# A change to a kernel

A Trainium2 kernel in raw Bass for eight cores. Each change is traced through the code before it is run; then its result is given, and at the end why.

## The inputs

From the reference program:

~~~python
D_MODEL = 2048
BATCH = 8
SEQ = 2048
DEPTH = 4
CHUNK = 64
QBLK = 128
EPS = 1e-6
A_HEADS = 8
A_NOPE = 128
A_ROPE = 64
A_VDIM = 128
A_QLORA = 512
A_KVLORA = 256
ROPE_THETA = 10000.0
B_HEADS = 8
B_HDIM = 128
B_PREV = 8
B_BAND = (B_PREV + 1) * CHUNK
REL_CLIP = 128
SG_WIDTH = D_MODEL
SG_GROUPS = 8
SG_LEN = 128
A_WIDTH = A_HEADS * A_VDIM
B_WIDTH = B_HEADS * B_HDIM
AB_WIDTH = A_WIDTH + B_WIDTH
AB_IN = A_QLORA + A_KVLORA + A_ROPE + 3 * B_WIDTH + AB_WIDTH
N_EVEN = (DEPTH + 1) // 2
N_ODD = DEPTH // 2
kernel_name = "hybrid_mla_bandattn_gmlp_sandwich_adaln"
def setup_inputs(seed: int = 0) -> dict:
    key = jax.random.key(seed)
    ks = jax.random.split(key, 20)
    f32 = jnp.float32
    nrm = lambda k, shp, s: jax.random.normal(k, shp, f32) * s
    return {
        "x": nrm(ks[0], (BATCH, SEQ, D_MODEL), 1.0),
        "c": nrm(ks[1], (BATCH, D_MODEL), 1.0),
        "w_mod": nrm(ks[2], (DEPTH, D_MODEL, 3 * D_MODEL), 0.5 * D_MODEL ** -0.5),
        "b_mod": nrm(ks[3], (DEPTH, 3 * D_MODEL), 0.01),
        "g_pre": 1.0 + nrm(ks[4], (DEPTH, D_MODEL), 0.05),
        "g_post": 1.0 + nrm(ks[5], (DEPTH, D_MODEL), 0.05),
        "ab_w_in": nrm(ks[6], (N_EVEN, D_MODEL, AB_IN), D_MODEL ** -0.5),
        "a_g_q": 1.0 + nrm(ks[7], (N_EVEN, A_QLORA), 0.05),
        "a_w_uq": nrm(ks[8], (N_EVEN, A_QLORA, A_HEADS * (A_NOPE + A_ROPE)), A_QLORA ** -0.5),
        "a_g_kv": 1.0 + nrm(ks[9], (N_EVEN, A_KVLORA), 0.05),
        "a_w_ukv": nrm(ks[10], (N_EVEN, A_KVLORA, A_HEADS * (A_NOPE + A_VDIM)), A_KVLORA ** -0.5),
        "b_rel_bias": nrm(ks[11], (N_EVEN, B_HEADS, 2 * REL_CLIP + 1), 0.5),
        "ab_w_out": nrm(ks[12], (N_EVEN, AB_WIDTH, D_MODEL), AB_WIDTH ** -0.5),
        "sg_w_in": nrm(ks[13], (N_ODD, D_MODEL, 3 * SG_WIDTH), D_MODEL ** -0.5),
        "sg_ln_g": 1.0 + nrm(ks[14], (N_ODD, SG_WIDTH), 0.05),
        "sg_ln_b": nrm(ks[15], (N_ODD, SG_WIDTH), 0.01),
        "sg_w_s": nrm(ks[16], (N_ODD, SG_GROUPS, SG_LEN, SG_LEN), 0.5 * SG_LEN ** -0.5),
        "sg_b_s": 1.0 + nrm(ks[17], (N_ODD, SG_GROUPS, SG_LEN), 0.05),
        "sg_w_out": nrm(ks[18], (N_ODD, SG_WIDTH, D_MODEL), SG_WIDTH ** -0.5),
    }
~~~

## The kernel

This version passes the check below. Parts that the changes do not touch are left out, as marked.

~~~python
import numpy as np
from contextlib import ExitStack
import concourse.bass as bass
import concourse.mybir as mybir
from concourse.bass_utils import run_bass_kernel_spmd
F32 = mybir.dt.float32
BF16 = mybir.dt.bfloat16
AF = mybir.ActivationFunctionType
ALU = mybir.AluOpType
S = 2048
D = 2048
DEPTH = 4
# ... lines 13 to 27 left out
        self.pr = {}
# ... lines 29 to 34 left out
class Prog:
    NS = 16
    def __init__(self, nc, es):
        self.nc = nc
        self.sem = {e: es.enter_context(nc.semaphore("s_" + e)) for e in CE}
# ... lines 40 to 74 left out
    def op(self, eng, fn, r=(), w=(), wp=(), sig=True, dma=False):
# ... lines 76 to 79 left out
        wp = [u for t in wp for u in (t, *t.al)]
# ... lines 81 to 108 left out
        for t in wp:
            _merge(waits, t.r)
            if not t.closed:
                _merge(waits, t.pr)
        if eng == "pe":
            waits.pop("pe", None)
        elif xs:
# ... lines 116 to 127 left out
            else:
                waits.pop(eng, None)
# ... lines 130 to 161 left out
        self.stream[eng].append((waits, fn, inc))
# ... lines 163 to 174 left out
def build(depth=DEPTH):
# ... lines 176 to 181 left out
    x_in = din("x", [S, D])
# ... lines 183 to 200 left out
    sg_w_out = din("sg_w_out", [2, D, D])
# ... lines 202 to 204 left out
    XS = [dscr("XA", [S, D], F32), dscr("XB", [S, D], F32)]
# ... lines 206 to 208 left out
    with es:
        def sb(name, shape, dt):
            return es.enter_context(nc.sbuf_tensor(name, list(shape), dt))
        RG = [sb("RG0", [128, 32800], BF16), sb("RG1", [128, 32800], BF16)]
        G = [RG[r][:, 0:32768].rearrange("p (k t) -> p k t", t=2048) for r in range(2)]
        W = sb("W", [128, 16384], BF16)
        R = sb("R", [128, 11 * 2048 + 32], BF16)
# ... lines 216 to 218 left out
        st = sb("st", [128, 64], F32)
# ... lines 220 to 223 left out
        GT = [[[Tok("G%d_%d_%d" % (r, k, t)) for t in range(16)] for k in range(16)] for r in range(2)]
# ... lines 225 to 228 left out
        PS_t = [Tok("PS%d" % i, psum=True) for i in range(8)]
# ... lines 230 to 233 left out
        X_t = {id(XS[0]): [Tok("XA%d" % i) for i in range(16)], id(XS[1]): [Tok("XB%d" % i) for i in range(16)],
               id(out): [Tok("out%d" % i) for i in range(16)], id(x_in): [Tok("xin%d" % i) for i in range(16)]}
        MR_t = [[Tok("MR%d_%d" % (l, k)) for k in range(3)] for l in range(4)]
        VR_t = [Tok("VR%d" % i) for i in range(16)]
        def gt(r, ks, ts_):
            return [GT[r][k][t] for k in ks for t in ts_]
        T16 = range(16)
        def Rb(a, n):
            x = 32 if a >= 24 else 0
            assert a >= 24 or a + n <= 24
            return R[:, a * 512 + x:(a + n) * 512 + x]
        def Rf(a, n):
            return Rb(a, n).bitcast(F32)
        def RT(a, n):
            ks = []
            for k in range(a, a + n):
                if 16 <= k < 24:
                    ks += V_t[(k - 16) * 1024 // 1032:((k - 15) * 1024 - 1) // 1032 + 1]
                else:
                    ks.append(Rt[k])
            return list(dict.fromkeys(ks))
        def Wb(a, n):
            return W[:, a * 512:(a + n) * 512]
        def Wf(a, n):
            return Wb(a, n).bitcast(F32)
        def WT(a, n):
            return Wt[a:a + n]
        def bank(b):
            return PS[:, b * 512:(b + 1) * 512]
        def mm(o, lhsT, rhs, start, stop, r, w, sig, skip=False):
            if skip:
                P.op("pe", lambda e: e.matmul(o, lhsT, rhs, start=start, stop=stop, skip_group_check=True), r=r, w=w, sig=sig)
            else:
                P.op("pe", lambda e: e.matmul(o, lhsT, rhs, start=start, stop=stop), r=r, w=w, sig=sig)
        def act(o, i, func, r, w=(), wp=(), bias=None, scale=None, accum=None):
            kw = {}
            if bias is not None:
                kw["bias"] = bias
            if scale is not None:
                kw["scale"] = scale
            if accum is not None:
                kw["accum_out"] = accum
            P.op("act", lambda e: e.activation(out=o, in_=i, func=func, **kw), r=r, w=w, wp=wp)
# ... lines 277 to 281 left out
        def stt(eng, o, i0, sc, i1, op0, op1, r, w=(), wp=()):
            P.op(eng, lambda e: e.scalar_tensor_tensor(o, i0, sc, i1, op0, op1), r=r, w=w, wp=wp)
        def tt(eng, o, i0, i1, op, r, w=(), wp=()):
            P.op(eng, lambda e: e.tensor_tensor(o, i0, i1, op), r=r, w=w, wp=wp)
# ... lines 286 to 289 left out
        def mset(eng, o, val, w=(), wp=()):
            P.op(eng, lambda e: e.memset(o, val), w=w, wp=wp)
        def dma(q, o, i, r=(), w=(), wp=()):
            P.op(q, lambda e: e.dma_start(out=o, in_=i), r=r, w=w, wp=wp, dma=True)
        def dmaT(o, i, r=(), w=(), wp=()):
            P.op("sp", lambda e: e.dma_start_transpose(out=o, in_=i), r=r, w=w, wp=wp, dma=True)
# ... lines 296 to 304 left out
        def tile(t):
            return slice(t * 128, (t + 1) * 128)
        def rstd_of(c, s_, n, k=0):
# ... lines 308 to 310 left out
        def wload(view, src, toks):
            dma("pool", view, src.rearrange("(k p) c -> p k c", p=128), w=toks)
# ... lines 313 to 316 left out
        def mod_mm(l, k, s, buf, toks, b, gtile, gtoks):
# ... lines 318 to 320 left out
                dma("sp", gtile, strip_rows(b_mod[l, k * 2048:(k + 1) * 2048]), w=gtoks)
# ... lines 322 to 334 left out
                    dma("sp", gtile, strip_rows(g_pre[l] if k == 1 else g_post[l]), w=gtoks)
            if s == 7:
# ... lines 337 to 339 left out
                elif k == 2:
                    tt("dve", gtile, acc[:], gtile, ALU.mult, r=[acc_t] + gtoks, w=gtoks)
                elif gtile is not None:
                    cp("dve", gtile, acc[:], r=[acc_t], w=gtoks)
                dma("sp", MODROW[l, k].rearrange("(j c) -> j c", c=512), res[0:128:32, :], r=rest, w=[MR_t[l][k]])
        def rep_row(v):
            return v.unsqueeze(0).to_broadcast([128, v.shape[0]])
        def consts():
            dma("sp", ccol_t[:], ccol[:, :], wp=[c_t])
            dma("sp", crep_t[:], crep[:, :], wp=[c_t])
# ... lines 350 to 360 stand in the diff
        def load_ab(l):
            dma("sp", Rf(A_KB, 8), rep_row(MODROW[l, 1]), r=[MR_t[l][1]], w=RT(A_KB, 8))
# ... lines 363 to 391 stand in the diff
            loadx(0)
            dma("sp", Rf(0, 8), rep_row(MODROW[l, 2]), r=[MR_t[l][2]], w=RT(0, 8))
            loadx(1)
            loadx(2)
            if not last:
                load_ab(l + 1)
            for t in range(16):
# ... lines 399 to 405 stand in the diff
                        loadx(t + 3)
                else:
                    if t >= 1:
                        chain_b(t - 1)
                        if t + 2 < 16:
# ... lines 411 to 420 stand in the diff
        def load_lowrank_rest(i):
            wload(Wb(0, 10).rearrange("p (k c) -> p k c", c=320), ab_w_in[i, :, 512:832], WT(0, 10))
            for kc in range(4):
                dma("pool", Wb(12 + kc, 1).rearrange("p (h c) -> p h c", c=64),
                    a_w_uq[i, kc * 128:(kc + 1) * 128, :].rearrange("p (h c) -> p h c", c=192)[:, :, 128:192], w=WT(12 + kc, 1))
        def cq_tile(t, hr, yr, wcq, wcqt, late=None):
            b = nb()
# ... lines 428 to 434 stand in the diff
            act(sg, bank(b), AF.Square, r=[PS_t[b]], w=s_ + sgt, accum=st[:, c:c + 1])
            rs = rstd_of(c, s_, 512)
            stt("dve", sg, bank(b), rs, Wf(28, 2), ALU.mult, ALU.mult, r=[PS_t[b]] + s_ + WT(28, 2), w=sgt)
            def put():
                dmaT(G[yr][:, 12:16, tile(t)], sg, r=sgt, w=gt(yr, range(12, 16), [t]))
            if late is not None and t >= 12:
                late.append(put)
            else:
                put()
        def ckv_pass(hr, yr):
# ... lines 445 to 456 stand in the diff
                b = nb()
                for kc in range(16):
# ... lines 459 to 465 stand in the diff
                kr = bank(b)[:, 256:320]
                act(tmp, bank(b)[:, 0:256], AF.Square, r=[PS_t[b]], w=s_ + tmt, accum=st[:, c:c + 1])
                rs = rstd_of(c, s_, 256)
# ... lines 469 to 484 stand in the diff
                pv = bank(b).rearrange("p (h c) -> p h c", c=64)
                tt("dve", m1.rearrange("p (h c) -> p h c", c=64), pv, RC[:, cs].unsqueeze(1).to_broadcast([128, 8, 64]), ALU.mult,
                   r=[PS_t[b]] + RT(0, 4), w=m1t)
                pw = bank(b).rearrange("p (h a c) -> p h a c", a=2, c=32)[:, :, ::-1, :]
# ... lines 489 to 526 stand in the diff
            def ldtb(m):
                a = 24 + 2 * (m % 2)
                v = Rf(a, 2)[:, 0:384]
                dma("sp", v, tb43[i, m], w=RT(a, 2))
                ts("dve", v, v, crep_t[:, i * 8 + m:i * 8 + m + 1], 128.0 ** 0.5, ALU.subtract, ALU.mult, r=RT(a, 2) + [c_t], w=RT(a, 2))
# ... lines 532 to 537 stand in the diff
                while k < len(later):
                    if pred(later[k]):
                        later.pop(k)[2]()
                    else:
                        k += 1
            def falloc():
                b = (fb["last"] + 1) % 2
                if fb["busy"] == b:
# ... lines 546 to 549 left out
            def tick():
                for e in later:
                    e[0] -= 1
                flush(lambda e: e[0] <= 0)
# ... lines 554 to 558 left out
            def group(items, done):
                st_ = {}
                fs = []
# ... lines 562 to 574 left out
            def proj(nkc, wv, wt, rhs, tg, done):
                def one(kc):
                    def f(b, last):
                        rv, rt = rhs(kc, tg)
                        mm(bank(b), wv[:, kc, :], rv, kc == 0, last, r=wt + rt, w=[PS_t[b]], sig=last)
                    return f
                return group([(one(kc), 1.0) for kc in range(nkc)], done)
            def rhs_h(kc, tg):
                return H[:, kc, tg * 512:(tg + 1) * 512], gt(hr, [kc], range(4 * tg, 4 * tg + 4))
# ... lines 584 to 592 stand in the diff
                a = 16 + 8 * (n % 2) if n < 8 else 16 + 4 * (n % 2)
                wv = Wb(a, 4).rearrange("p (k c) -> p k c", c=128)
                items = []
                for j in range(4):
                    for kc in range(16):
                        def f(b, last, t=4 * tg + j, j=j, kc=kc):
                            mm(bank(b)[:, j * 128:(j + 1) * 128], H[:, kc, tile(t)], wv[:, kc, :], kc == 0, kc == 15,
                               r=gt(hr, [kc], [t]) + WT(a, 4), w=[PS_t[b]], sig=last)
                        items.append((f, 0.26))
                def done(b):
                    ta = 36 + 2 * (gk["k"] % 2)
# ... lines 604 to 611 stand in the diff
            def kbuf(n):
                return 8 + 4 * (n % 2)
            def vbuf(n):
                p = n % 2
                if n >= 8 and (n - 8) % 4 < 2:
                    c0 = 14 * 2048 + 2064 * p
                    lin = gt(yr, [14, 15], T16) + [GX_t[yr]]
# ... lines 619 to 622 left out
                c0 = 8192 + 2064 * p
                return R[:, c0:c0 + 2064].rearrange("p (t d) -> p t d", d=129), lambda t: [V_t[4 * p + t // 4]]
            def twos(n):
                vv, vt = vbuf(n)
                mset("dve", vv[:, :, 128:129], 2.0, w=list(dict.fromkeys(x for t in T16 for x in vt(t))))
            def qk_fill(n, which, tg):
                a = qbuf(n) if which == "q" else kbuf(n)
                if n < 8:
                    wa = 16 + 8 * (n % 2)
                    if which == "q":
                        wv, wt, nkc, rhs = Wb(wa + 4, 1).rearrange("p (k c) -> p k c", c=128), WT(wa + 4, 1), 4, rhs_cq
                    else:
                        wv, wt, nkc, rhs = Wb(wa + 5, 1).rearrange("p (k c) -> p k c", c=256)[:, :, 0:128], WT(wa + 5, 1), 2, rhs_ckv
                else:
                    wa = 4 * (n % 2) + (0 if which == "q" else 8)
                    wv, wt, nkc, rhs = Wb(wa, 4).rearrange("p (k c) -> p k c", c=128), WT(wa, 4), 16, rhs_h
                eng = "dve"
                def done(b):
                    evac(eng, Rb(a, 4)[:, tgs(tg)], b, slice(0, 512), RT(a + tg, 1))
                return proj(nkc, wv, wt, rhs, tg, done)
            def va_fill(n, tg):
                wa = 16 + 8 * (n % 2)
                wv = Wb(wa + 5, 1).rearrange("p (k c) -> p k c", c=256)[:, :, 128:256]
                vv, vt = vbuf(n)
                items = []
                for j in range(4):
# ... lines 649 to 658 stand in the diff
                    cp("dve", vv[:, 4 * tg:4 * tg + 4, 0:128], bank(b).rearrange("p (t d) -> p t d", d=128), r=[PS_t[b]], wp=[V_t[4 * (n % 2) + tg]])
                return group(items, done)
            def vb_fill(p, t2):
                wv = Wb(24, 8).rearrange("p (k c) -> p k c", c=256)
                items = []
                for j in range(2):
                    for kc in range(16):
                        def f(b, last, j=j, kc=kc):
                            t = 2 * t2 + j
                            mm(bank(b)[:, j * 256:(j + 1) * 256], H[:, kc, tile(t)], wv[:, kc, :], kc == 0, kc == 15,
                               r=gt(hr, [kc], [t]) + WT(24, 8), w=[PS_t[b]], sig=last)
                        items.append((f, 0.55))
                def done(b):
                    for x in range(2):
# ... lines 673 to 676 left out
                        if x == 0:
                            act(o, i_, AF.Copy, r=[PS_t[b]], wp=w)
# ... lines 679 to 716 stand in the diff
            mq = list(mods)
            mstate = {"load": 0, "mm": 0}
            n_a = max(0, len(mq) - 8)
            assert all(e[1] for e in mq[:n_a]) and not any(e[1] for e in mq[n_a:])
            cur = [-1]
            def mbuf(k):
                if k < n_a:
                    a = 8 * (k % 2)
                    return Wb(a, 8), WT(a, 8)
# ... lines 726 to 741 left out
            def head_tiles(n, g):
                tiles = []
                if n < 8:
                    for kt in range(4 * g + 4):
                        c0 = 0 if kt < 4 * g else (kt - 4 * g) * 128
# ... lines 747 to 766 left out
            def s_stage(x):
                n, g, idx, nt, (kt, c0, c1, kind) = jobs[x]
                b = SB + x % 3
                pt, ptt = ptb(x)
                ps = bank(b)[:, c0:c1]
# ... lines 772 to 802 left out
            def pv_stage(x):
                n, g, idx, nt, (kt, c0, c1, kind) = jobs[x]
                pt, ptt = ptb(x)
                vv, vt = vbuf(n)
                for j in range(c0 // 128, c1 // 128):
                    b = obank(n, g, j // 2)
                    o = bank(b)[:, (j % 2) * 129:(j % 2) * 129 + 129]
                    last = idx == qlast[n, g, j]
                    mm(o, pt[:, j * 128:(j + 1) * 128], vv[:, kt, :], idx == 0 and j % 2 == 0, last, r=vt(kt) + ptt, w=[PS_t[b]],
                       sig=last or j == c1 // 128 - 1, skip=True)
                    if last:
# ... lines 814 to 819 stand in the diff
                rec, rt = st2[:, 2 * k:2 * k + 2], [st2_t[k]]
                sa = 40 + (4 * n + g) % 4
                sv, svt = Rb(sa, 1), RT(sa, 1)
# ... lines 823 to 836 stand in the diff
                        m_mm()
                        if mstate["load"] < n_a:
                            m_load()
                elif len(mq) and 7 <= n <= 10:
                    third = n_head[n] // 3
                    done = mstate["mm"] - n_a - 2 * (n - 7)
                    if mstate["load"] == mstate["mm"] and (done == 0 or done == 1 and hj >= third + 6):
# ... lines 844 to 849 stand in the diff
            for k in range(min(2, n_a)):
# ... lines 851 to 864 stand in the diff
            for x in range(nj + LA):
# ... lines 866 to 907 stand in the diff
            wload(Wb(a, 16).rearrange("p (k c) -> p k c", c=512), sg_w_in[i, :, 2048 + cg * 512:2048 + (cg + 1) * 512], WT(a, 16))
        def odd_layer(i, l, hr, mods, next_wcq):
            yr = 1 - hr
            H, Y = G[hr], G[yr]
            w_in = sg_w_in[i]
            BST = Rf(6, 2)
            bst_t = [RT(6, 1), RT(7, 1)]
            E = Rf(32, 8).rearrange("p (c i) -> p c i", i=128)
# ... lines 916 to 922 left out
            lt = RT(7, 1)
            tk = {"tmp": 0, "stage": 0}
            def tmpb():
                k = 2 * (tk["tmp"] % 3)
                tk["tmp"] += 1
                return Rf(k, 2), RT(k, 2)
            def setup(part):
# ... lines 930 to 936 stand in the diff
                mset("dve", raw[0:64, :, 64:128], 0.0, wp=rawt)
# ... lines 938 to 945 stand in the diff
                        fc = half * 8 + j
                        g = fc // 2
                        stt("dve", E[:, fc, :], bank(b)[:, (g % 4) * 128:(g % 4 + 1) * 128], lnb[:, fc:fc + 1], bsr[:, g * 128:(g + 1) * 128],
                            ALU.mult, ALU.add, r=[PS_t[b]] + lt + bsrt, wp=Et)
            bank_st = [Tok("bst%d" % t) for t in range(16)]
            def v_tile(cg, t):
                b = nb()
                a = 16 * (cg % 2)
                wv = Wb(a, 16).rearrange("p (k c) -> p k c", c=512)
                for kc in range(16):
                    mm(bank(b), H[:, kc, tile(t)], wv[:, kc, :], kc == 0, kc == 15, r=gt(hr, [kc], [t]) + WT(a, 16), w=[PS_t[b]], sig=(kc == 15))
                s_, stt_ = tmpb()
                act(s_, bank(b), AF.Copy, r=[PS_t[b]], w=stt_)
                dma("sp", VR[tile(t), cg * 512:(cg + 1) * 512], s_, r=stt_, wp=[VR_t[t]])
# ... lines 960 to 970 left out
            def v_load(t):
                a = 8 + 8 * (t % 2)
                dma("sp", Rf(a, 8), VR[tile(t), :], r=[VR_t[t]], w=RT(a, 8))
# ... lines 974 to 979 left out
            def mix(t):
                va = 24 + 4 * (t % 2)
                for q in range(4):
# ... lines 983 to 989 left out
                    tmp = None
# ... lines 991 to 1055 left out
            for p in range(12):
                nm = per[p] if mq else 0
                state["pl"] = 0
                for k in range(min(nm, 2)):
                    m_load(p)
                if not nm and p < 11:
                    next_weights(p)
                steps = 16 if p < 4 else 8
# ... lines 1064 to 1070 stand in the diff
                        todo -= 1
                        if todo == 0 and p < 11:
# ... lines 1073 to 1092 stand in the diff
                            unit(2 * pr + s % 2, s // 2)
                            if s == 0:
# ... lines 1095 to 1111 stand in the diff
                    todo -= 1
                    if todo == 0 and p < 11:
                        next_weights(p)
        def startup():
            hr, yr = 0, 1
            consts()
# ... lines 1118 to 1131 stand in the diff
                loadx(t)
            load_lowrank_rows(0)
            for k in range(16):
                mod_mm(*mq[k], *mbuf(k), nb(), Wf(24, 2), WT(24, 2))
                if k == 7:
                    dma("sp", Rf(A_KB, 8), rep_row(MODROW[0, 1]), r=[MR_t[0][1]], w=RT(A_KB, 8))
# ... lines 1138 to 1143 left out
            HTS = [(Rb(24, 4), RT(24, 4)), (Wb(16, 4), WT(16, 4)), (Wb(20, 4), WT(20, 4))]
            sc = set()
            def scale(t):
# ... lines 1147 to 1149 left out
                x, xt = xs[t]
                ht, htt = HTS[t % 3]
# ... lines 1152 to 1154 left out
            for t in range(19):
                if t < 16:
                    x, xt = xs[t]
                    ht, htt = HTS[t % 3]
# ... lines 1159 to 1166 left out
        def whole():
            startup()
            Xcur = x_in
            hr = 0
            for l in range(depth):
                yr = 1 - hr
                i = l // 2
                last = l + 1 == depth
                Xnext = out if last else XS[(l + 1) % 2]
                if l % 2 == 0:
# ... lines 1177 to 1183 left out
                    if l:
                        late = []
                        for t in range(16):
                            cq_tile(t, hr, yr, G[yr][:, :, 1536:2048], lambda kc: gt(yr, [kc], range(12, 16)), late)
                        for f in late:
                            f()
                        dma("sp", Rf(0, 4), ropec[:, :], w=RT(0, 4))
                        dma("sp", Rf(4, 4), ropes[:, :], w=RT(4, 4))
                    def wo(cg, n):
                        return G[hr][:, n, cg * 512:(cg + 1) * 512], gt(hr, [n], range(4 * cg, 4 * cg + 4))
# ... lines 1194 to 1200 stand in the diff
                    if not last:
                        def nw(r):
                            wload(G[r][:, :, 1536:2048], ab_w_in[i + 1, :, 0:512], gt(r, T16, range(12, 16)))
                    odd_layer(i, l, hr, mods, nw)
# ... lines 1205 to 1214 stand in the diff
                Xcur = Xnext
        whole()
        fin_ = {}
        for t in X_t[id(out)]:
            _merge(fin_, t.w)
        P.stream["sp"].append((fin_, None, None))
        with nc.Block() as block:
            @block.tensor
            def _(e):
                P.emit("pe", e)
            @block.scalar
            def _(e):
                P.emit("act", e)
            @block.vector
            def _(e):
                P.emit("dve", e)
            @block.gpsimd
            def _(e):
                P.emit("pool", e)
            @block.sync
            def _(e):
# ... lines 1236 to 1238 left out
def _host_inputs(inputs, b):
# ... lines 1240 to 1244 left out
    def cols(m):
# ... lines 1246 to 1257 left out
    half = 32
# ... lines 1259 to 1293 left out
~~~

## The check

Each version is built for the chip and then run in the instruction-level simulator with its race detector on. The run must end, and the outputs must be finite and agree with the reference within bounds. A version can fail by a data race, a semaphore race, a deadlock, NaN or inf, wrong values, a read of memory that it has not written, or a refusal by the build. The simulator fills memory that was never written with NaN and refuses most reads of bytes that still belong to an earlier tile.

## Change 1, to the kernel above

~~~diff
--- before.py
+++ after.py
@@ -350,11 +350,16 @@
             act(ccol_t[:], ccol_t[:], AF.Silu, r=[c_t], w=[c_t])
             cp("dve", csrep[:].rearrange("p (k c) -> p k c", c=32), ccol_t[:].unsqueeze(2).to_broadcast([128, 16, 32]), r=[c_t], w=[c_t])
         A_KB, B_KB = 8, 16
-        XB_ = [("R", 24), ("R", 32), ("W", 16)]
         HT_ = [("R", 40), ("W", 24)]
-        def xbuf(t):
-            k, a = XB_[(t + 2) % 3]
-            return (Rf(a, 8), RT(a, 8)) if k == "R" else (Wf(a, 8), WT(a, 8))
+        def b3(v):
+            return v.rearrange("p (a b) -> p a b", b=256)
+        def xbuf(t, hx):
+            k = (t + 2) % 3
+            if k == 2:
+                return b3(Wf(16, 8)), WT(16, 8)
+            if hx is None:
+                return b3(Rf(24 + 8 * k, 8)), RT(24 + 8 * k, 8)
+            return G[hx][:, 8 * k:8 * k + 8, 1024:1536].bitcast(F32), gt(hx, range(8 * k, 8 * k + 8), range(8, 12))
         def htbuf(t):
             k, a = HT_[t % 2]
             return (Rb(a, 4), RT(a, 4)) if k == "R" else (Wb(a, 4), WT(a, 4))
@@ -363,29 +368,30 @@
             dma("sp", Rf(B_KB, 8), rep_row(MODROW[l, 0]), r=[MR_t[l][0]], w=RT(B_KB, 8))
         def h_scale(x, xt, ht, htt):
             c, s_ = newst()
-            act(ht, x, AF.Square, r=xt, w=s_ + htt, accum=st[:, c:c + 1])
+            act(b3(ht), x, AF.Square, r=xt, w=s_ + htt, accum=st[:, c:c + 1])
             rs = rstd_of(c, s_, D)
-            stt("dve", x, x, rs, Rf(A_KB, 8), ALU.mult, ALU.mult, r=xt + s_ + RT(A_KB, 8), w=xt)
+            stt("dve", x, x, rs, b3(Rf(A_KB, 8)), ALU.mult, ALU.mult, r=xt + s_ + RT(A_KB, 8), w=xt)
         def h_shift(x, xt, ht, htt, hr, t):
-            tt("dve", ht, x, Rf(B_KB, 8), ALU.add, r=xt + RT(B_KB, 8), w=htt)
+            tt("dve", b3(ht), x, b3(Rf(B_KB, 8)), ALU.add, r=xt + RT(B_KB, 8), w=htt)
             dmaT(G[hr][:, :, tile(t)], ht, r=htt, w=gt(hr, T16, [t]))
-        def boundary(l, yr, wout, corder, Xcur, Xnext, last, begun=None):
+        def boundary(l, yr, ym, wout, corder, Xcur, Xnext, last, begun=None, odd=False):
+            hx = 1 - yr if odd else None
             def loadx(t):
-                x, xt = xbuf(t)
-                dma("sp", x, Xcur[tile(t), :], r=[X_t[id(Xcur)][t]], w=xt)
+                x, xt = xbuf(t, hx)
+                dma("sp", x, b3(Xcur[tile(t), :]), r=[X_t[id(Xcur)][t]], w=xt)
             def chain_a(t):
                 bs = 4 * (t % 2)
                 ps = PS[:, bs * 512:(bs + 4) * 512]
                 pt = PS_t[bs:bs + 4]
-                x, xt = xbuf(t)
+                x, xt = xbuf(t, hx)
                 c, s_ = newst()
                 act(G[yr][:, :, tile(t)], ps.rearrange("p (k c) -> p k c", c=128), AF.Square, r=pt, w=s_ + gt(yr, T16, [t]), accum=st[:, c:c + 1])
                 rs = rstd_of(c, s_, D)
                 stt("dve", ps, ps, rs, Rf(0, 8), ALU.mult, ALU.mult, r=s_ + RT(0, 8), w=pt)
-                tt("dve", x, x, ps, ALU.add, r=pt + xt, w=xt)
-                dma("sp", Xnext[tile(t), :], x, r=xt, w=[X_t[id(Xnext)][t]])
+                tt("dve", x, x, b3(ps), ALU.add, r=pt + xt, w=xt)
+                dma("sp", b3(Xnext[tile(t), :]), x, r=xt, w=[X_t[id(Xnext)][t]])
             def chain_b(t):
-                x, xt = xbuf(t)
+                x, xt = xbuf(t, hx)
                 ht, htt = htbuf(t)
                 h_scale(x, xt, ht, htt)
                 h_shift(x, xt, ht, htt, yr, t)
@@ -399,7 +405,7 @@
                 bs = 4 * (t % 2)
                 for cg in corder:
                     for n in range(begun.get(cg, 0) if begun and t == 0 else 0, 16):
-                        out_mm(yr, wout, t, cg, n)
+                        out_mm(yr, wout, t, cg, n, ym)
                 chain_a(t)
                 if last:
                     if t + 3 < 16:
@@ -411,10 +417,11 @@
                             loadx(t + 2)
             if not last:
                 chain_b(15)
-        def out_mm(yr, wout, t, cg, n):
+        def out_mm(yr, wout, t, cg, n, ym):
             b = 4 * (t % 2) + cg
             wv, wt = wout(cg, n)
-            mm(bank(b), G[yr][:, n, tile(t)], wv, n == 0, n == 15, r=[GT[yr][n][t]] + wt, w=[PS_t[b]], sig=(n == 15))
+            mm(bank(b), G[yr][:, ym[n], tile(t)], wv, n == 0, n == 15, r=[GT[yr][ym[n]][t]] + wt, w=[PS_t[b]], sig=(n == 15))
+        YC = [0, 1, 2, 3, 4, 5, 6, 8, 9, 7, 10, 11, 12, 13, 14, 15]
         def load_lowrank_rows(i):
             dma("sp", Wf(28, 2), rep_row(a_g_q[i]), w=WT(28, 2))
             dma("sp", Wf(30, 1), rep_row(a_g_kv[i]), w=WT(30, 1))
@@ -428,7 +435,7 @@
             for kc in range(16):
                 mm(bank(b), G[hr][:, kc, tile(t)], wcq[:, kc, :], kc == 0, kc == 15, r=[GT[hr][kc][t]] + wcqt(kc), w=[PS_t[b]], sig=(kc == 15))
             k = t % 6
-            ch, q = 1 + k // 3, k % 3
+            ch, q = 1 + k // 2, k % 2
             sg = G[yr][:, ch, q * 512:(q + 1) * 512]
             sgt = gt(yr, [ch], range(4 * q, 4 * q + 4))
             c, s_ = newst()
@@ -445,12 +452,11 @@
             Y = G[yr]
             RC, RS = Rf(0, 4), Rf(4, 4)
             def stage(a, t):
-                a += 4 * (t // 4 % 2)
-                return Rb(a, 4).rearrange("p (c t d) -> p c t d", t=4, d=128), RT(a, 4)
-            for k in range(2):
-                sv, svt = stage(8, 4 * k)
-                mset("dve", sv[:, 2, :, 64:128], 0.0, w=svt)
-                mset("dve", sv[:, 3, :, 0:64], 0.0, wp=svt)
+                a += t % 8
+                return Rb(a, 1), RT(a, 1)
+            for t in range(8):
+                sv, svt = stage(8, t)
+                mset("dve", sv[:, 320:448], 0.0, w=svt)
             def swap(v):
                 return v[:, ::-1, :]
             def ckv(t):
@@ -459,7 +465,6 @@
                     mm(bank(b)[:, 0:320], G[hr][:, kc, tile(t)], Wb(0, 10)[:, kc * 320:(kc + 1) * 320], kc == 0, kc == 15,
                        r=[GT[hr][kc][t]] + WT(0, 10), w=[PS_t[b]], sig=(kc == 15))
                 sv, svt = stage(8, t)
-                q = t % 4
                 c, s_ = newst()
                 tmp, tmt = Rf(36 + t % 2, 1), RT(36 + t % 2, 1)
                 cs = slice(t * 64, (t + 1) * 64)
@@ -469,16 +474,15 @@
                 tt("dve", tmp[:, 0:64], kr, RC[:, cs], ALU.mult, r=[PS_t[b]] + RT(0, 4), w=tmt)
                 tt("dve", tmp[:, 64:128].rearrange("p (a c) -> p a c", c=32), swap(kr.rearrange("p (a c) -> p a c", c=32)),
                    RS[:, cs].rearrange("p (a c) -> p a c", c=32), ALU.mult, r=[PS_t[b]] + RT(4, 4), wp=tmt)
-                stt("dve", sv[:, 0:2, q, :], bank(b)[:, 0:256].rearrange("p (c d) -> p c d", d=128), rs,
-                    Wf(30, 1).rearrange("p (c d) -> p c d", d=128), ALU.mult, ALU.mult, r=[PS_t[b]] + s_ + WT(30, 1), wp=svt)
-                tt("pool", sv[:, 2, q, 0:64], tmp[:, 0:64], tmp[:, 64:128], ALU.add, r=tmt, wp=svt)
-                tt("pool", sv[:, 3, q, 64:128], tmp[:, 0:64], tmp[:, 64:128], ALU.add, r=tmt, wp=svt)
+                stt("dve", sv[:, 0:256], bank(b)[:, 0:256], rs, Wf(30, 1), ALU.mult, ALU.mult, r=[PS_t[b]] + s_ + WT(30, 1), wp=svt)
+                tt("pool", sv[:, 256:320], tmp[:, 0:64], tmp[:, 64:128], ALU.add, r=tmt, wp=svt)
+                tt("pool", sv[:, 448:512], tmp[:, 0:64], tmp[:, 64:128], ALU.add, r=tmt, wp=svt)
+                dmaT(Y[:, 8:12, tile(t)], sv, r=svt, w=gt(yr, range(8, 12), [t]))
             def qr(t):
                 b = nb()
                 for kc in range(4):
                     mm(bank(b), Y[:, 12 + kc, tile(t)], Wb(12 + kc, 1), kc == 0, kc == 3, r=[GT[yr][12 + kc][t]] + WT(12 + kc, 1), w=[PS_t[b]], sig=(kc == 3))
                 sv, svt = stage(16, t)
-                q = t % 4
                 a1, a2 = 28 + 2 * (t % 2), 32 + 2 * (t % 2)
                 m1, m1t, m2, m2t = Rf(a1, 2), RT(a1, 2), Rf(a2, 2), RT(a2, 2)
                 cs = slice(t * 64, (t + 1) * 64)
@@ -489,38 +493,28 @@
                 tt("dve", m2.rearrange("p (h a c) -> p h a c", a=2, c=32), pw,
                    RS[:, cs].rearrange("p (a c) -> p a c", c=32).unsqueeze(1).to_broadcast([128, 8, 2, 32]), ALU.mult,
                    r=[PS_t[b]] + RT(4, 4), w=m2t)
-                tt("pool", sv[:, :, q, :], m1.rearrange("p (c d) -> p c d", d=128), m2.rearrange("p (c d) -> p c d", d=128), ALU.add,
-                   r=m1t + m2t, wp=svt)
+                tt("pool", sv, m1, m2, ALU.add, r=m1t + m2t, w=svt)
+                dmaT(Y[:, 4:8, tile(t)], sv, r=svt, w=gt(yr, range(4, 8), [t]))
             for t in range(16):
                 ckv(t)
                 qr(t)
-                if t % 4 == 3:
-                    ts4 = range(t - 3, t + 1)
-                    cols = slice((t - 3) * 128, (t + 1) * 128)
-                    def put(sv, svt, c, o, **kw):
-                        dmaT(o.rearrange("p (t d) -> p t d", d=128), sv[:, c, :, :].rearrange("p t d -> p (t d)"), r=svt, **kw)
-                    sv, svt = stage(8, t)
-                    put(sv, svt, 0, Y[:, 8, cols], w=gt(yr, [8], ts4))
-                    put(sv, svt, 1, Rb(24, 4)[:, cols], w=RT(24 + t // 4, 1))
-                    put(sv, svt, 2, Y[:, 10, cols], w=gt(yr, [10], ts4))
-                    put(sv, svt, 3, Y[:, 11, cols], w=gt(yr, [11], ts4))
-                    sv, svt = stage(16, t)
-                    for j in range(4):
-                        put(sv, svt, j, Y[:, 3 + 2 * j, cols], w=gt(yr, [3 + 2 * j], ts4))
         def even_layer(i, l, hr, mods, lowrank, wout):
             yr = 1 - hr
             H, Y = G[hr], G[yr]
             w_in = ab_w_in[i]
-            ROPE_C = [3, 5, 7, 9]
+            ROPE_C = [4, 5, 6, 7]
+            yc = YC
+            def ldg(n):
+                a = 16 + 8 * (n % 2) if n < 8 else 16 + 4 * (n % 2)
+                wload(Wb(a, 4).rearrange("p (k c) -> p k c", c=128), w_in[:, 3904 + n * 128:4032 + n * 128], WT(a, 4))
             def ldw(n):
                 if n < 8:
                     a = 16 + 8 * (n % 2)
-                    wload(Wb(a, 4).rearrange("p (k c) -> p k c", c=128), w_in[:, 3904 + n * 128:4032 + n * 128], WT(a, 4))
                     wload(Wb(a + 4, 1).rearrange("p (k c) -> p k c", c=128), a_w_uq[i, :, n * 192:n * 192 + 128], WT(a + 4, 1))
                     wload(Wb(a + 5, 1).rearrange("p (k c) -> p k c", c=256), a_w_ukv[i, :, n * 256:(n + 1) * 256], WT(a + 5, 1))
                 else:
                     m, p = n - 8, n % 2
-                    for a, c0 in ((4 * p, 832), (8 + 4 * p, 1856), (16 + 4 * p, 4928)):
+                    for a, c0 in ((4 * p, 832), (8 + 4 * p, 1856)):
                         wload(Wb(a, 4).rearrange("p (k c) -> p k c", c=128), w_in[:, c0 + m * 128:c0 + (m + 1) * 128], WT(a, 4))
             def ldv(p):
                 wload(Wb(24, 8).rearrange("p (k c) -> p k c", c=256), w_in[:, 2880 + p * 256:2880 + (p + 1) * 256], WT(24, 8))
@@ -532,6 +526,7 @@
             SB, FB, OB = 2, 0, 5
             fb = {"busy": None, "last": 1}
             gk = {"k": 0}
+            gate_done = set()
             later = []
             def flush(pred):
                 k = 0
@@ -584,9 +579,7 @@
             def rhs_cq(kc, tg):
                 return Y[:, 12 + kc, tg * 512:(tg + 1) * 512], gt(yr, [12 + kc], range(4 * tg, 4 * tg + 4))
             def rhs_ckv(kc, tg):
-                if kc == 0:
-                    return Y[:, 8, tg * 512:(tg + 1) * 512], gt(yr, [8], range(4 * tg, 4 * tg + 4))
-                return Rb(24, 4)[:, tg * 512:(tg + 1) * 512], RT(24 + tg, 1)
+                return Y[:, 8 + kc, tg * 512:(tg + 1) * 512], gt(yr, [8 + kc], range(4 * tg, 4 * tg + 4))
             def tgs(tg):
                 return slice(tg * 512, (tg + 1) * 512)
             def gate_fill(n, tg):
@@ -604,8 +597,9 @@
                     gk["k"] += 1
                     th, tht = Rf(ta, 2), RT(ta, 2)
                     act(th, bank(b), AF.Tanh, r=[PS_t[b]], w=tht, scale=0.5)
-                    later.append([6, b, lambda: stt("dve", Y[:, n, tgs(tg)], th, 1.0, bank(b), ALU.add, ALU.mult, r=[PS_t[b]] + tht,
-                                                    w=gt(yr, [n], range(4 * tg, 4 * tg + 4)))])
+                    later.append([6, b, lambda: stt("dve", Y[:, yc[n], tgs(tg)], th, 1.0, bank(b), ALU.add, ALU.mult, r=[PS_t[b]] + tht,
+                                                    w=gt(yr, [yc[n]], range(4 * tg, 4 * tg + 4))), (n, tg)])
+                    gate_done.add((n, tg))
                 return group(items, done)
             def qbuf(n):
                 return 4 * (n % 2)
@@ -649,10 +643,7 @@
                     for kc in range(2):
                         def f(b, last, j=j, kc=kc):
                             t = 4 * tg + j
-                            if kc == 0:
-                                lv, lt = Y[:, 8, tile(t)], gt(yr, [8], [t])
-                            else:
-                                lv, lt = Rb(24, 4)[:, tile(t)], RT(24 + tg, 1)
+                            lv, lt = Y[:, 8 + kc, tile(t)], gt(yr, [8 + kc], [t])
                             mm(bank(b)[:, j * 128:(j + 1) * 128], lv, wv[:, kc, :], kc == 0, kc == 1, r=lt + WT(wa + 5, 1), w=[PS_t[b]], sig=last)
                         items.append((f, 0.35))
                 def done(b):
@@ -679,38 +670,47 @@
                         else:
                             cp("dve", o, i_, r=[PS_t[b]], wp=w)
                 return group(items, done)
+            def pause(c):
+                return [(lambda: None, c)]
+            def fill_pre():
+                fs = []
+                for tg in range(4):
+                    fs += qk_fill(0, "q", tg) + qk_fill(0, "k", tg) + va_fill(0, tg)
+                return fs
             def fill_a(n):
-                fs = []
-                if n == 0:
-                    for tg in range(4):
-                        fs += gate_fill(n, tg)
-                    for tg in range(4):
-                        fs += qk_fill(n, "q", tg) + qk_fill(n, "k", tg) + va_fill(n, tg)
-                    return fs
-                for tg in range(4):
-                    fs += qk_fill(n, "q", tg) + gate_fill(n, tg) + qk_fill(n, "k", tg) + va_fill(n, tg)
-                return fs
+                g = [gate_fill(n, tg) for tg in range(4)]
+                if n == 7:
+                    return g[0] + g[1] + g[2] + g[3] + pause(3) + [(lambda: ldv(0), 0.0), (lambda: (twos(8), twos(9)), 0.0)] + fill_b(8)
+                q = [qk_fill(n + 1, "q", tg) for tg in range(4)]
+                k = [qk_fill(n + 1, "k", tg) for tg in range(4)]
+                v = [va_fill(n + 1, tg) for tg in range(4)]
+                p1, p3 = pause(1), pause(3)
+                return (g[0] + g[1] + p3 + q[0] + q[1] + p1 + k[0] + p1 + k[1] + p1 + g[2] + p3 + v[0] + p1 + v[1] + p1 + q[2] + p1 + q[3] + p1
+                        + g[3] + p3 + k[2] + p1 + k[3] + p1 + v[2] + p1 + v[3])
             def fill_b(n):
                 m = n - 8
                 fs = []
-                if n == 8:
-                    fs.append((lambda: (twos(8), twos(9)), 0.0))
                 if m % 2 == 1:
                     for t2 in range(4, 8):
                         fs += vb_fill(m // 2, t2)
+                    if m < 7:
+                        fs.append((lambda: ldv(m // 2 + 1), 0.0))
                 for tg in range(4):
                     fs += qk_fill(n, "q", tg) + qk_fill(n, "k", tg)
-                    if m % 2 == 0:
+                    if m % 2 == 0 and m:
                         fs += vb_fill(m // 2, tg)
                     fs += gate_fill(n, tg)
                     if n == 15:
                         fs.append((lambda tg=tg: load_wout(tg), 0.0))
+                if m == 0:
+                    for tg in range(4):
+                        fs += vb_fill(0, tg)
                 return fs
             def fill_out():
                 fs = []
                 for cg in range(2):
                     for nn in range(15):
-                        fs.append((lambda cg=cg, nn=nn: out_mm(yr, wout, 0, cg, nn), 1.0))
+                        fs.append((lambda cg=cg, nn=nn: out_mm(yr, wout, 0, cg, nn, yc), 1.0))
                 return fs
             def load_wout(cg):
                 wload(H[:, :, tgs(cg)], ab_w_out[i, :, tgs(cg)], gt(hr, T16, range(4 * cg, 4 * cg + 4)))
@@ -814,6 +814,10 @@
                         if idx == max(qlast[n, g, j], qlast[n, g, j ^ 1]) and (j % 2 == 1 or qlast[n, g, j ^ 1] < idx):
                             fins.append((x + 1, n, g, j // 2))
             def fin(n, g, pr):
+                while (n, g) not in gate_done:
+                    fstep()
+                if any(e[3] == (n, g) for e in later):
+                    flush(lambda e: e[3] == (n, g))
                 b = obank(n, g, pr)
                 ov = bank(b)[:, 0:258].rearrange("p (j d) -> p j d", d=129)
                 k = (2 * (4 * n + g) + pr) % 8
@@ -823,14 +827,14 @@
                 recip(rec, ov[:, :, 128], r=[PS_t[b]], w=rt)
                 for j in range(2):
                     t = 4 * g + 2 * pr + j
-                    stt("dve", sv[:, (2 * pr + j) * 128:(2 * pr + j + 1) * 128], ov[:, j, 0:128], rec[:, j:j + 1], Y[:, n, tile(t)], ALU.mult, ALU.mult,
-                        r=[PS_t[b], GT[yr][n][t]] + rt, wp=svt)
+                    stt("dve", sv[:, (2 * pr + j) * 128:(2 * pr + j + 1) * 128], ov[:, j, 0:128], rec[:, j:j + 1], Y[:, yc[n], tile(t)], ALU.mult, ALU.mult,
+                        r=[PS_t[b], GT[yr][yc[n]][t]] + rt, wp=svt)
                 if (n, g) in half:
-                    dmaT(Y[:, n, tgs(g)].rearrange("p (t d) -> p t d", d=128), sv, r=svt, w=gt(yr, [n], range(4 * g, 4 * g + 4)))
+                    dmaT(Y[:, yc[n], tgs(g)].rearrange("p (t d) -> p t d", d=128), sv, r=svt, w=gt(yr, [yc[n]], range(4 * g, 4 * g + 4)))
                 half.add((n, g))
             half = set()
             def poll(n, hj):
-                if fb["busy"] is not None:
+                if fb["busy"] is not None or later:
                     return
                 if n < 6 and n_a:
                     if min(n_a, (n * 40 + hj) * n_a // 230) > mstate["mm"]:
@@ -844,6 +848,7 @@
                         m_load()
                     elif mstate["load"] > mstate["mm"] and (done == 0 and hj >= third + 4 or done == 1 and hj >= 2 * third + 6):
                         m_mm()
+            ldg(0)
             ldw(0)
             ldw(1)
             lowrank()
@@ -851,14 +856,17 @@
                 m_load()
             twos(0)
             twos(1)
-            for f, c in fill_a(0):
+            fq = {"fl": fill_pre(), "em": 0.0, "n": 0, "hj": 0}
+            def fstep():
+                f, c = fq["fl"].pop(0)
                 f()
+                fq["em"] += c
                 tick()
-            flush(lambda e: True)
+                poll(fq["n"], fq["hj"])
+            while fq["fl"]:
+                fstep()
             LA = 4
-            fl = []
-            tot = em = 0.0
-            hj = 0
+            tot = 0.0
             cur[0] = -1
             nj = len(jobs)
             n_head = [40] * 8 + [28] * 8
@@ -866,42 +874,35 @@
                 if x < nj:
                     n = jobs[x][0]
                     if n != cur[0]:
-                        while fl:
-                            fl.pop(0)[0]()
-                            tick()
+                        while fq["fl"]:
+                            fstep()
                         cur[0] = n
-                        hj = 0
+                        if n < 7:
+                            ldg(n + 1)
                         if n + 2 < 16:
                             ldw(n + 2)
-                        if n >= 7 and n % 2 == 1 and n < 15:
-                            ldv((n + 1 - 8) // 2)
+                        if n == 7:
+                            ldg(8)
+                        if 7 <= n < 14:
+                            ldg(n + 2)
                         if 7 <= n < 15:
                             ldtb(n + 1 - 8)
-                        if n + 1 < 8:
-                            fl = fill_a(n + 1)
-                        elif n + 1 < 16:
-                            fl = fill_b(n + 1)
-                        else:
+                        if n == 15:
                             flush(lambda e: True)
-                            fl = fill_out()
-                        tot = sum(c for _, c in fl)
-                        em = 0.0
+                        fq.update(fl=fill_a(n) if n < 8 else fill_b(n + 1) if n < 15 else fill_out(), em=0.0, n=n, hj=0)
+                        tot = sum(c for _, c in fq["fl"])
                     s_stage(x)
-                    hj += 1
-                    poll(n, hj)
-                    while fl and em < tot * hj / n_head[n]:
-                        f, c = fl.pop(0)
-                        f()
-                        em += c
-                        tick()
-                        poll(n, hj)
+                    fq["hj"] += 1
+                    poll(n, fq["hj"])
+                    while fq["fl"] and fq["em"] < tot * fq["hj"] / n_head[n]:
+                        fstep()
                 if x >= LA:
                     pv_stage(x - LA)
                     while fins and (fins[0][0] <= x - LA or x == nj + LA - 1):
                         fin(*fins.pop(0)[1:])
             assert mstate["mm"] == len(mq)
-            while fl:
-                fl.pop(0)[0]()
+            while fq["fl"]:
+                fstep()
             return {0: 15, 1: 15}
         def wv_load(i, cg):
             a = 16 * (cg % 2)
@@ -930,7 +931,7 @@
                 bsr, bsrt = Rf(8, 4), RT(8, 4)
                 on, ont = Rb(24, 1)[:, 0:128], RT(24, 1)
                 if part:
-                    return setup2(bsr, bsrt, on, ont)
+                    return setup2(bsr, bsrt, on, ont, part - 1)
                 dma("sp", lng, lng_col[:, i * 16:(i + 1) * 16], w=lt)
                 dma("sp", lnb, lnb_col[:, i * 16:(i + 1) * 16], wp=lt)
                 dma("pool", raw, sg_w_s[i].rearrange("g i j -> i g j"), w=rawt)
@@ -938,8 +939,8 @@
                 dmaT(wsT, Rb(42, 2), r=rawt, w=wst)
                 dma("sp", bsr, rep_row(sg_b_s[i]), w=bsrt)
                 mset("dve", on, 1.0, w=ont)
-            def setup2(bsr, bsrt, on, ont):
-                for half in range(2):
+            def setup2(bsr, bsrt, on, ont, half):
+                if True:
                     b = nb()
                     mm(bank(b), on, Rb(40, 2)[:, half * 512:(half + 1) * 512], True, True, r=ont + wst, w=[PS_t[b]], sig=True)
                     for j in range(8):
@@ -1064,7 +1065,7 @@
                 todo = nm
                 for s in range(steps):
                     fr = s / steps
-                    if todo and fr >= ((0.3, 0.45, 0.6) if p else (0.5, 0.65))[nm - todo]:
+                    if todo and fr >= ((0.3, 0.45, 0.6) if p else (0.6, 0.75))[nm - todo]:
                         m_mm()
                         if nm == 3 and todo == 3:
                             m_load(p)
@@ -1073,20 +1074,22 @@
                             next_weights(p)
                     if p < 4:
                         v_tile(p, s)
-                        if p == 0 and s in (6, 15):
-                            setup(s == 15)
+                        if p == 0 and s in (6, 12, 14):
+                            setup({6: 0, 12: 1, 14: 2}[s])
                         if p == 3:
                             if s == 2:
                                 v_load(0)
                                 v_load(1)
                             if s >= 7 and s % 2 == 1:
                                 v_norm((s - 7) // 2)
+                                v_load((s - 7) // 2 + 2)
                                 if s >= 9:
                                     mix((s - 9) // 2)
-                                    v_load((s - 9) // 2 + 2)
                                     state["mix"] += 1
                     else:
                         pr = p - 4
+                        if p == 9 and s == 7:
+                            wload(Rb(24, 16).rearrange("p (k c) -> p k c", c=512), sg_w_out[i, :, 1024:1536], RT(24, 16))
                         if pr < 7:
                             unit(2 * pr + s // 4, s % 4)
                         else:
@@ -1095,17 +1098,17 @@
                                 wload(Wb(0, 16).rearrange("p (k c) -> p k c", c=512), sg_w_out[i, :, 1536:2048], WT(0, 16))
                             if s % 2 == 1:
                                 tg = s // 2
-                                if tg < 3:
+                                if tg < 2:
                                     wload(H[:, :, tg * 512:(tg + 1) * 512], sg_w_out[i, :, tg * 512:(tg + 1) * 512], gt(hr, T16, range(4 * tg, 4 * tg + 4)))
-                                elif next_wcq is not None:
+                                elif tg == 3 and next_wcq is not None:
                                     next_wcq(hr)
                         if state["mix"] < 16:
                             t = state["mix"]
                             if t + 1 < 16:
                                 v_norm(t + 1)
+                                if t + 3 < 16:
+                                    v_load(t + 3)
                             mix(t)
-                            if t + 2 < 16:
-                                v_load(t + 2)
                             state["mix"] += 1
                 while todo:
                     m_mm()
@@ -1118,14 +1121,14 @@
             xs = {}
             for t in range(16):
                 k = (6, 7, 0, 1)[t] if t < 4 else 2 + t % 4
-                xs[t] = (RG[yr][:, k * 4096:(k + 1) * 4096].bitcast(F32), gt(yr, [2 * k, 2 * k + 1], T16))
+                xs[t] = (b3(RG[yr][:, k * 4096:(k + 1) * 4096].bitcast(F32)), gt(yr, [2 * k, 2 * k + 1], T16))
             mq = [(0, k, s) for k in (1, 0) for s in range(8)]
             def mbuf(k):
                 j = k % 8
                 return RG[hr][:, j * 4096:(j + 1) * 4096], gt(hr, [2 * j, 2 * j + 1], T16)
             def loadx(t):
                 x, xt = xs[t]
-                dma("sp", x, x_in[tile(t), :], r=[X_t[id(x_in)][t]], w=xt)
+                dma("sp", x, b3(x_in[tile(t), :]), r=[X_t[id(x_in)][t]], w=xt)
             for k in range(8):
                 mod_load(*mq[k], *mbuf(k))
             for t in range(8):
@@ -1194,7 +1197,7 @@
                     begun = even_layer(i, l, hr, mods, lambda: ckv_pass(hr, yr), wo)
                     if not last:
                         wv_load(i, 0)
-                    boundary(l, yr, wo, (0, 1, 2, 3), Xcur, Xnext, last, begun)
+                    boundary(l, yr, YC, wo, (0, 1, 2, 3), Xcur, Xnext, last, begun)
                 else:
                     mods = [] if last else [(l + 1, k, s) for k in (1, 0, 2) for s in range(8)]
                     nw = None
@@ -1205,10 +1208,12 @@
                     if not last:
                         load_lowrank_rows(i + 1)
                     def wo(cg, n):
-                        if cg < 3:
+                        if cg < 2:
                             return G[hr][:, n, cg * 512:(cg + 1) * 512], gt(hr, [n], range(4 * cg, 4 * cg + 4))
+                        if cg == 2:
+                            return Rb(24 + n, 1), RT(24 + n, 1)
                         return Wb(n, 1), WT(n, 1)
-                    boundary(l, yr, wo, (3, 0, 1, 2), Xcur, Xnext, last)
+                    boundary(l, yr, range(16), wo, (3, 2, 0, 1), Xcur, Xnext, last, odd=True)
                     if not last:
                         load_lowrank_rest(i + 1)
                 hr = yr
~~~

### Trace

1. Hunks in order.
 - `xbuf(t, hx)`: three X slots viewed as [128, 8, 256]; for an odd layer two lie in `G[hx]` columns 1024:1536, the third is W 16..23.
 - `h_scale`, `h_shift`, `boundary`: the same operations on `b3` views; new `ym`, `odd`.
 - `out_mm` and `YC`: a permutation of head to Y chunk.
 - `cq_tile`: staging in chunks 1..3, columns 0:1024.
 - `ckv_pass`: per-tile stages in R 8..15 and R 16..23, one four-chunk transpose each; c_kv in Y 8, 9, k-rope in 10, 11, q-rope in 4..7.
 - `even_layer`: `ldg` split from `ldw`, gate of head n < 8 moved into head n, `gate_done`, `fstep`, `fq`, `pause`, moved `ldv`.
 - Odd layer: `setup` in three parts, earlier `v_load`, `sg_w_out` column group 2 in R 24..39.
 - Startup: `b3` views.

2. X slots. `k = (t + 2) % 3`: t=0 gives W, t=1 gives G chunks 0..7, t=2 gives chunks 8..15, t=15 gives W. With `hx = 1 - yr` this is G[hr]. Does it meet the weights there? `wo` reads columns 0:1024 for cg<2, `next_wcq` fills 1536:2048, and X holds 1024:1536. The p=11 load for `tg == 2` is gone, so nothing else fills that strip. A strip is 512 bf16, 256 fp32 after the bitcast, times 8 chunks = 2048. Row step 2048 and offset 1024 are even, so fp32 alignment holds as the Trainium skill's SBUF page requires. Tokens `gt(hx, range(8k, 8k+8), range(8, 12))` name exactly those bytes.

3. `b3` shapes. `tt("dve", x, x, b3(ps), ...)` has 8 runs of 256 fp32; each stays in a bank, and only one input is PSUM. The Trainium skill's PSUM page limits VectorE to one PSUM tensor input, so this is legal. `ht` viewed 8x256 is the same contiguous row for `dmaT`. DRAM rows are split 8x256 on both sides. Closed.

4. Column group 2 in R 24..39. In `boundary`, R 0..7 holds the gain, 8..23 the load_ab rows, 40..43 an `ht`; W 16..23 X, 24..27 the other `ht`, 28..31 lowrank rows, 0..15 cg 3. No overlap. The load is issued at p=9, s=7. Could E (R 32..39) or the mix inputs (R 24..31) still be wanted? Mix at p=3 runs at s=9, 11, 13, 15: tiles 0..3. p=4 runs tiles 4..11; p=5, s=0..3, runs 12..15. Both are finished by p=5. Whether `unit` or the modulation buffers use R 24..39 at p=10 or 11 is in lines left out; the printed rule that `next_weights(p)` follows `todo == 0` points to modulation sharing the weight halves of W.

5. `v_load`. At s=2 tiles 0 and 1 load. s=7: `v_norm(0)`, `v_load(2)` into R 8..15. s=9: `v_norm(1)`, `v_load(3)`, `mix(0)`. s=15: `v_norm(4)`, `v_load(6)`, `mix(3)`. p=4, s=0: `v_norm(5)`, `v_load(7)`, `mix(4)`. t=12 loads 15, and nothing is loaded twice or skipped. Does `mix(t)` still need the fp32 row? Its visible source is `va = 24 + 4 * (t % 2)`; the rest is left out.

6. `setup`: s=6 part 0, s=12 half 0, s=14 half 1. `on`, `wsT` and `bsr` are made at s=6. `v_load` first touches R 8..11 at p=3. Both halves write distinct `fc` ranges of E, 0..7 and 8..15. Closed.

7. `ckv_pass`. Slot layout: 0:256 c_kv, 256:320 rope, 320:448 zeros, 448:512 rope. Chunk 10 is [kr, 0], chunk 11 is [0, kr]; right. Zeros are set once for eight slots and never overwritten, so t=8 in slot 0 still has them; its `wp` writes merge `t.r`, which covers the earlier transpose. R 16..23 goes through V_t: unit 17 maps to V_t[0:2], so neighbours only wait more. The `twos(0)` calls come after `lowrank()`. `Wf(30, 1)` survives the early `ldw(1)`, which stops at W 29. The transposes all go out on sp, so one stream; the Trainium skill's DMA page forbids two in flight together.

8. `cq_tile`: t=0..5 use (1,0),(1,1),(2,0),(2,1),(3,0),(3,1), columns at most 1024. That avoids weights at 1536 and X at 1024. In startup chunk 3 belongs to x tile 3; staging reaches it with cq tile 4, and its projection needs a finished H tile 4. The exact startup lag is left out, but chunk 1 under x tile 2 was the tighter existing case.

9. Y chunk reuse.
 - Head 4 gates into chunk 4, q-rope of heads 0, 1; head 5 into 5 (heads 2, 3); head 6 into 6 (heads 4, 5). Gates are issued inside head n, so earlier S jobs are already emitted.
 - Head 7 goes to chunk 8: all head 7 k and v fills were in `fill_a(6)`, drained before.
 - Head 8 goes to 9 during n=7; head 9 to 7 during n=8, after head 7's S jobs.
 - Heads 10, 11 take 10, 11 after n=8. Chunks 12, 13 are free of c_q after head 7's q.
 - V of heads 8, 9 enters 14, 15 during n=7, after the last c_q use. Gate 14 in n=13 overlaps only V of head 12: four jobs of 28 permit about 38 of 266 cost units, while the first gate needs about 66, so the lagging PV reads are out.
`out_mm` uses `ym[n]` with unpermuted weights n, and `fin` uses `yc[n]`; consistent.

10. Weight slots. `ldg(n+1)` at head n reuses the slot of gate n-1, drained. `ldw(n+2)` reuses head n's q, k, v weights, used during n-1. At n=7 `ldg(8)` fills W 16..19 and `ldg(9)` W 20..23; gate 7 sits in W 24..27 and `ldv(0)` stands after its four groups. `ldv(1)` stands in `fill_b(9)` after t2=7, before `fill_b(10)`. `ldg(15)` goes out at n=13. Every gate from 0 to 15 is loaded once.

11. `fin`. Can `fstep` pop an empty list? For n<8 gates are in `fill_a(n)`; trailing fins of head n come after the drain. For n>=8 the gate was in the preceding fill. `later` entries now have four fields and `e[3]` reads the fourth; the only printed append supplies it. So each gate product is emitted before its read, and every dependency points backwards in emission, which leaves no cycle.

12. `fill_a` and V buffers. `va_fill(n+1)` overwrites V of head n-1, whose PV trails by four jobs. About 125 cost units over 40 jobs allows 12.5 in four; V comes after two gates of 16.6. Forced steps start only with head n's own fins. Closed.

13. `poll` with `or later`. Mods must finish or `assert mstate["mm"] == len(mq)` stops the build. n<6: the last falls due at hj=30 of head 5, leaving ten jobs of gaps. n=8: due at hj=24 of 28; `fill_b(9)` ends its last q group near 88% and k near 94%, with `later` empty. Enough gaps remain.

14. Weighing. No printed step fails. The riskiest new access is the gate write into reused Y chunks against late readers, closed by the order traced in step 9 and the drain `while fq["fl"]`. The remaining doubt is R 24..39 from p=9 and the fp32 row in `mix`, both resting on left-out lines. The forecast is a pass.

Verdict before the run: it passes the check (chance of passing: 80 in 100).

### Result

The version passed the check. It also gave the right result on a Trainium2 chip.

## Why change 1 passed

A near version failed with a data race:

~~~text
RaceCondition: Single-core race (core 0)
WRITE(R) without proper synchronization with prior op WRITE(R) which is DVE instruction #1385, but this WRITE is only synchronized with DVE instructions through #1380.
Prior Instruction I-42279 : DVE TensorScalarPtr out=[dt.float32@R_set+9232:[[11280, 128], [1, 128]]] in=[dt.float32@PS_set+3584:[[4096, 128], [1, 128]], dt.float32@R_set+1944:[[11280, 128], [1, 1]], dt.float32@R_set+2560:[[11280, 128], [1, 128]]] op0=AluOpType.mult reverse0=False op1=AluOpType.add reverse1=False apply_transpose=False is_tensor_scalar_addr=False is_scalar_tensor_tensor=True is_tensor_tensor_scan=False negate_second_output=False  update:S[s_dve]++1
[cut]
~~~

From that version to this one:

~~~diff
--- before.py
+++ after.py
@@ -932,5 +932,5 @@
                 on, ont = Rb(24, 1)[:, 0:128], RT(24, 1)
                 if part:
-                    return setup2(bsr, bsrt, on, ont, part // 2)
+                    return setup2(bsr, bsrt, on, ont, part - 1)
                 dma("sp", lng, lng_col[:, i * 16:(i + 1) * 16], w=lt)
                 dma("sp", lnb, lnb_col[:, i * 16:(i + 1) * 16], wp=lt)
@@ -1076,5 +1076,5 @@
                         v_tile(p, s)
                         if p == 0 and s in (6, 12, 14):
-                            setup((s - 6) // 3)
+                            setup({6: 0, 12: 1, 14: 2}[s])
                         if p == 3:
                             if s == 2:
~~~

The tightest place is the split of `setup` into three calls. `setup({6: 0, 12: 1, 14: 2}[s])` with `part - 1` gives half 0 at s=12 and half 1 at s=14. So `fc = half * 8 + j` covers 0..7 and then 8..15, each once. That matters because E is written with `wp=Et`. For `wp` the printed merge takes `t.r` and, if the token is open, `t.pr`. Two partial writes with no read or other wait between them are therefore safe only if disjoint.

In the near version `(s - 6) // 3` gives 2 at s=12 and again at s=14, and `part // 2` gives 1 both times. Half 1 is done twice and half 0 never.

The message fits. R has 11280 fp32 per row and E starts at fp32 element 8208, so 9232 is E at fc=8. The PSUM operand 3584 is bank 7, column 0. The bsr operand 2560 is 2048 + 4·128, so g=4. That is half 1, j=0. The later write is not printed; it is likely the same element at s=14, ordered only through #1380 while the prior is #1385. The deciding rule, disjoint partial writes, comes from the code together with the message. That fc 0..7 of E would stay unwritten is not run.

The trace in hindsight. The forecast was right. Step 6 decided it: halves 0 and 1 at s=12 and s=14 on distinct `fc` ranges.

False details, none changing the outcome:
- Step 4, "28..31 lowrank rows": the printed loads fill W 28..30.
- Step 9, "266 cost units": 4 × 66.24 is about 265. "V of heads 8, 9 enters 14, 15 during n=7" holds for t2 0..3; t2 4..7 follow in `fill_b(9)` at n=8.
- Step 12, "About 125" and "12.5 in four": the sum is 120.76, so about 12.1. "V comes after two gates": three precede `v[0]`.
- Step 10, "`ldw(n+2)` reuses head n's q, k, v weights": not at n=6 and n=7, where `ldw(8)` and `ldw(9)` fill slots in W 0..15 and heads 6 and 7 have theirs in W 20, 21 and W 28, 29; from head 8 on `ldw` loads q and k only.

Steps 4, 5 and 8 leaned on left-out lines (`unit`, `mix`, the startup lag). The passing run settles those doubts for this build.

To carry over. When a setup is split over loop steps, evaluate the part index at every listed step and confirm that each half runs exactly once, since partial writes to one token with no read or other wait between them rely on being disjoint.
